# A change to a kernel

A Trainium2 kernel in Tile. Each change is traced through the code before it is run; then its result is given, and at the end why.

## The inputs

From the reference program:

~~~python
D_MODEL = 1024
BATCH = 1
SEQ = 512
DEPTH = 1
HEAD_DIM = 64
N_HEADS_DSA = 8
N_HEADS_MOBA = 8
N_IDX_HEADS = 4
IDX_DIM = 64
DSA_TOPK = 256
MOBA_BLOCK = 256
MOBA_TOPK = 3
N_BUCKETS = 32
MAX_DISTANCE = 128
D_FF = 2816
Q_BLOCK = 128
MOBA_Q_CHUNK = 32
EPS = 1e-6
W_DSA = N_HEADS_DSA * HEAD_DIM
W_MOBA = N_HEADS_MOBA * HEAD_DIM
W_IDX_Q = N_IDX_HEADS * IDX_DIM
SPLIT_SIZES = (W_DSA, W_DSA, W_DSA, W_MOBA, W_MOBA, W_MOBA, W_IDX_Q, IDX_DIM, N_IDX_HEADS, 2 * D_MODEL)
SPLIT_POINTS = tuple(int(v) for v in np.cumsum(SPLIT_SIZES)[:-1])
D_IN = int(sum(SPLIT_SIZES))
kernel_name = 'hybrid_dsa_moba_gated_macaron'
_drawn_inputs = setup_inputs
def setup_inputs(seed: int = 0) -> dict:
    key = jax.random.key(seed)
    ks = jax.random.split(key, 20)
    f32 = jnp.float32
    L = DEPTH
    def dense(k, shape):
        return jax.random.normal(k, shape, f32) * (shape[-2] ** -0.5)
    def gain(k, shape):
        return 1.0 + 0.02 * jax.random.normal(k, shape, f32)
    return {
        'x': jax.random.normal(ks[0], (BATCH, SEQ, D_MODEL), f32),
        'ffn1_norm': gain(ks[1], (L, D_MODEL)),
        'ffn1_w_gu': dense(ks[2], (L, D_MODEL, 2 * D_FF)),
        'ffn1_w_down': dense(ks[3], (L, D_FF, D_MODEL)),
        'mix_norm': gain(ks[4], (L, D_MODEL)),
        'w_in': dense(ks[5], (L, D_MODEL, D_IN)),
        'b_gate': 0.1 * jax.random.normal(ks[6], (L, 2 * D_MODEL), f32),
        'q_norm_dsa': gain(ks[7], (L, HEAD_DIM)),
        'k_norm_dsa': gain(ks[8], (L, HEAD_DIM)),
        'q_norm_moba': gain(ks[9], (L, HEAD_DIM)),
        'k_norm_moba': gain(ks[10], (L, HEAD_DIM)),
        'w_branch_dsa': dense(ks[11], (L, W_DSA, D_MODEL)),
        'w_branch_moba': dense(ks[12], (L, W_MOBA, D_MODEL)),
        'w_out': dense(ks[13], (L, D_MODEL, D_MODEL)),
        'ffn2_norm': gain(ks[14], (L, D_MODEL)),
        'ffn2_w_gu': dense(ks[15], (L, D_MODEL, 2 * D_FF)),
        'ffn2_w_down': dense(ks[16], (L, D_FF, D_MODEL)),
        'rel_bias': 0.1 * jax.random.normal(ks[17], (N_BUCKETS, N_HEADS_DSA + N_HEADS_MOBA), f32),
    }
def setup_inputs(seed=0):
    import zlib
    import numpy as np
    out = dict(_drawn_inputs(seed))
    spreads = {}
    factors = {'ffn1_norm': 4.873,
     'mix_norm': 5.413,
     'b_gate': 8.0,
     'q_norm_dsa': 8.0,
     'k_norm_dsa': 8.0,
     'q_norm_moba': 8.0,
     'k_norm_moba': 8.0,
     'ffn2_norm': 7.302,
     'rel_bias': 5.91}
    for name, (base, spread) in spreads.items():
        noise = np.random.default_rng([zlib.crc32(name.encode()), seed]).standard_normal(out[name].shape)
        drawn = base * np.exp(spread * noise) if base else spread * noise
        out[name] = __import__('jax').numpy.asarray(drawn.astype(out[name].dtype))
    for name, factor in factors.items():
        out[name] = (out[name] * factor).astype(out[name].dtype)
    return out
~~~

## The kernel

This version passes the check below.

~~~python
import math
from contextlib import ExitStack
import numpy as np
import concourse.bass as bass
import concourse.tile as tile
from concourse import mybir
from concourse._compat import with_exitstack
from concourse.masks import make_identity
F32 = mybir.dt.float32
F32R = mybir.dt.float32r
AF = mybir.ActivationFunctionType
ALU = mybir.AluOpType
P = 128
S = 512
D = 1024
F = 2816
DH = 64
NB = 32
TOPK = 128
EPS = 1e-6
BIG = 1e30
NQ = S // P
KD = D // P
NF = F // P
TMPS, RAWS = 8, 2
AHEAD_A, AHEAD_B, GATES, GATES_B = 14, 14, 7, 3
PIN = (0, 20, 28, 31)
LAG = 11
LAG_Q = 4
SPIN = 10
HURRY = 200
EVERY = 2
C_QA, C_KA, C_VA, C_QB, C_KB, C_VB, C_QI, C_KI, C_G = 0, 512, 1024, 1536, 2048, 2560, 3072, 3328, 3396
U_QA, U_KA, U_QB, U_KB, U_QI, U_KI, U_G = 0, 4, 8, 12, 16, 18, 19
NOSYNC = mybir.DependencyInfo(mybir.DependencyClass.NoSync, mybir.DependencyReason.DATA)
def f32(ap):
    return ap.bitcast(F32)
@with_exitstack
def block_kernel(ctx, tc, x, gains, wgu1, wd1, w_in, w_v, wb_a, wb_b, w_out, wgu2, wd2, rel_bias, onehot, out):
    nc = tc.nc
    def pool(name, bufs=1, **kw):
        return ctx.enter_context(tc.tile_pool(name=name, bufs=bufs, **kw))
    cp = pool("const")
    sb = pool("sb")
    ps = pool("ps", space=bass.MemoryType.PSUM)
    dr = pool("dr", space=bass.MemoryType.DRAM)
    uid = [0]
    group = {"kind": None, "ops": [], "load": None}
    def table_op(kind, *a, **k):
        def after(prior, make):
            op = make()
            for x in prior:
                tc.add_manual_dep(op.ins, x.ins.name, NOSYNC, reason="table set")
            return op
        if group["kind"] != kind:
            prior, group["kind"], group["ops"], group["load"] = group["ops"][-16:], kind, [], None
            group["load"] = after(prior, lambda: nc.scalar.preload_act_table_set(kind))
        op = after([group["load"]], lambda: nc.scalar.activation(*a, **k))
        group["ops"].append(op)
        return op
    def sigmoid(*a, **k):
        table_op("sigmoid_and_others", *a, AF.Sigmoid, **k)
    def log_exp(out, src, fn, **k):
        table_op("natural_log_exp_and_others", out, src, fn, **k)
    ctx.enter_context(tc.manual_schedule(engines={mybir.EngineType.PE}))
    def T(tag, bufs, shape=(P, S), dt=F32, p=sb):
        uid[0] += 1
        return p.tile(list(shape), dt, tag=tag, name=f"{tag}{uid[0]}", bufs=bufs)
    def tmp(dt=F32):
        return T("tmp", TMPS, (P, S), dt)
    def mmps():
        return T("mm", 3, p=ps)
    def sps():
        return T("s", 2, p=ps)
    def tps():
        return T("pt", 2, p=ps)
    def wtiles(n):
        return (T(t, b, (P, 1024), dt)[:, 0:n] for t, b, dt in (("raw", RAWS, F32), ("whi", 3, F32R), ("wlo", 3, F32R)))
    def wsplit(raw, hi, lo, eng=nc.gpsimd):
        nc.scalar.activation(hi, raw, AF.Copy)
        eng.tensor_sub(lo, raw, f32(hi))
    def wunit(src):
        raw, hi, lo = wtiles(src.shape[1])
        nc.sync.dma_start(raw, src)
        wsplit(raw, hi, lo)
        return tuple(a.rearrange("p (k c) -> p k c", c=P) for a in (hi, lo))
    def mm3(pt, wh, wl, xh, xl, start, stop):
        nc.tensor.matmul(pt, wh, xh, start=start, stop=False)
        nc.tensor.matmul(pt, wh, xl, start=False, stop=False)
        nc.tensor.matmul(pt, wl, xh, start=False, stop=stop)
    def run(gen):
        for _ in gen:
            pass
    def together(gens):
        for _ in zip(*gens):
            pass
        for g in gens:
            run(g)
    def mmk(pt, w, xs):
        wh, wl = w
        n = wh.shape[1]
        for k in range(n):
            mm3(pt, wh[:, k, :], wl[:, k, :], xs[k][0], xs[k][1], k == 0, k == n - 1)
            yield
    def pair_a():
        return T("a", 16, (P, S), F32R), T("a", 16, (P, S), F32R)
    def split(dst, src):
        hi, lo = dst
        nc.scalar.activation(hi, src, AF.Copy)
        nc.vector.tensor_sub(lo, src, f32(hi))
        return dst
    HALF = (slice(0, DH), slice(DH, P))
    ident = cp.tile([P, P], F32, name="ident")
    make_identity(nc, ident)
    onesd = cp.tile([P, P], F32, name="onesd")
    nc.gpsimd.memset(onesd, 1.0 / D)
    bd = cp.tile([P, P], F32R, name="bd")
    nc.gpsimd.memset(f32(bd), 0.0)
    nc.gpsimd.memset(f32(bd)[0:DH, 0:DH], 1.0 / DH)
    nc.gpsimd.memset(f32(bd)[DH:P, DH:P], 1.0 / DH)
    idle = tmp()[:, 0:P]
    nc.vector.memset(idle, 0.0)
    warm = T("o", 1, p=ps)
    for _ in range(SPIN):
        nc.tensor.matmul(warm[:, 0:P], idle, idle, start=True, stop=True)
    G_N1, G_MIX, G_N2, G_BG, G_QA, G_KA, G_QB, G_KB = 0, 8, 16, 24, 40, 41, 42, 43
    gT = cp.tile([P, 44], F32, name="gT")
    nc.scalar.dma_start(gT, gains)
    epst = cp.tile([P, 1], F32, name="epst")
    nc.gpsimd.memset(epst, EPS)
    gqk = cp.tile([P, 4], F32, name="gqk")
    for i, f in enumerate((-0.125, -0.5, -0.125, -0.5)):
        nc.gpsimd.tensor_scalar(gqk[:, i:i + 1], gT[:, G_QA + i:G_QA + i + 1], f, None, op0=ALU.mult)
    def blocks(a):
        return a.rearrange("p (t c) -> p t c", c=P)
    def rev(a):
        o = a[:, P - 1:P]
        return bass.AP(o.tensor, o.offset, [list(o.ap[0]), [P, NQ], [-1, P]])
    def gcol(i):
        return gT[:, i:i + 1]
    h = [cp.tile([P, S], F32, name=f"h{c}") for c in range(KD)]
    def scaled(c, g0, src):
        xh = T("x", 16, (P, S), F32R)
        xl = T("x", 16, (P, S), F32R)
        g = gcol(g0 + c)
        nc.scalar.activation(xh, src, AF.Copy, scale=g)
        nc.vector.scalar_tensor_tensor(xl, src, g, f32(xh), op0=ALU.mult, op1=ALU.subtract)
        return xh, xl
    def squares(c, ssum):
        if c == 0:
            nc.scalar.activation(ssum, h[c], AF.Square)
        else:
            sq = tmp()
            nc.scalar.activation(sq, h[c], AF.Square)
            nc.vector.tensor_add(ssum, ssum, sq)
    def norm_tile(c, g0, ssum):
        x2 = scaled(c, g0, h[c])
        squares(c, ssum)
        return x2
    def rsqrt_parts(v):
        y, b = tmp(), tmp()
        log_exp(y, v, AF.Ln, bias=epst)
        log_exp(y, y, AF.Exp, scale=-0.5)
        nc.scalar.activation(b, y, AF.Square)
        nc.vector.scalar_tensor_tensor(b, v, EPS, b, op0=ALU.add, op1=ALU.mult)
        return y, b
    def norm_r(ssum):
        p = tps()
        nc.tensor.matmul(p, onesd, ssum, start=True, stop=True)
        y, b = rsqrt_parts(p)
        r = T("R", 1)
        nc.vector.tensor_scalar(y, y, -0.5, None, op0=ALU.mult)
        nc.vector.scalar_tensor_tensor(r, b, -3.0, y, op0=ALU.add, op1=ALU.mult)
        return r
    PARTS = ((0, 8), (8, 8), (16, 6))
    whole, halves = (slice(0, S),), (slice(0, S // 2), slice(S // 2, S))
    def ffn(xs, wgu, wd, after, lead, halves=whole):
        tiles = []
        begun = [0]
        def start():
            f = begun[0]
            if f < NF:
                begun[0] += 1
                for pt, u in ((mmps(), f), (sps(), NF + f)):
                    tiles.append((pt, mmk(pt, wunit(wgu[u]), xs)))
        r = lead(tiles, start, begun)
        for f0, nf in PARTS:
            acts = []
            for f in range(f0, f0 + nf):
                if begun[0] <= f:
                    start()
                if f in hooks:
                    hooks.pop(f)()
                (pg, gg), (pu, gu) = tiles.pop(0), tiles.pop(0)
                run(gg)
                run(gu)
                g1, s, u1 = tmp(), tmp(), tmp()
                nc.vector.tensor_mul(g1, pg, r)
                sigmoid(s, g1)
                nc.vector.tensor_mul(u1, pu, r)
                nc.vector.tensor_mul(g1, g1, s)
                nc.vector.tensor_mul(u1, g1, u1)
                acts.append(split(pair_a(), u1))
            last = f0 + nf == NF
            for c in range(KD):
                w = wunit(wd[c][:, f0 * P:(f0 + nf) * P])
                for b in halves if last and c == KD - 1 else whole:
                    pd = mmps()[:, b]
                    run(mmk(pd, w, [[a[:, b] for a in x] for x in acts]))
                    nc.vector.scalar_tensor_tensor(h[c][:, b], pd, 0.5, h[c][:, b], op0=ALU.mult, op1=ALU.add)
                    if last:
                        after(c, b)
    xs1 = []
    ss1 = T("os", 1)
    def lead1(tiles, start, begun):
        ws = []
        for k in range(KD):
            nc.sync.dma_start(h[k], x[k * P:(k + 1) * P, :])
            if k % 2 == 0:
                pieces = [a.rearrange("p (k u c) -> p k u c", k=2, c=P) for a in wtiles(1024)]
            raw, hi, lo = (a[:, k % 2] for a in pieces)
            for i in range(2):
                nc.sync.dma_start(raw[:, 2 * i:2 * i + 2],
                                  wgu1[i * NF:i * NF + 2, :, k * P:(k + 1) * P].rearrange("u p c -> p u c"))
            ws.append((raw, hi, lo))
        pts = [f() for f in (mmps, mmps, sps, sps)]
        for k, (raw, hi, lo) in enumerate(ws):
            wsplit(raw, hi, lo, nc.vector)
            xs1.append(scaled(k, G_N1, h[k]))
            squares(k, ss1)
            if k == KD - 1:
                r = norm_r(ss1)
            for u, pt in enumerate(pts):
                mm3(pt, hi[:, u], lo[:, u], *xs1[k], k == 0, k == KD - 1)
        for u in (0, 2, 1, 3):
            tiles.append((pts[u], ()))
        begun[0] = 2
        start()
        return r
    tab = cp.tile([NB + 1, 16], F32, name="tab")
    nc.gpsimd.memset(tab, BIG)
    fd = dr.tile([16, 640], F32, name="fd")
    ohs = []
    def load_tables():
        nc.sync.dma_start(tab[0:NB, :], rel_bias)
        for i in range(2):
            ohs.append(tmp()[0:NB + 1, 0:320])
            nc.sync.dma_start(ohs[i], onehot[:, i * 320:(i + 1) * 320])
        nc.scalar.activation(tab[0:NB, :], tab[0:NB, :], AF.Copy, scale=-1.0)
    def make_tables():
        for i in range(2):
            p = tps()
            nc.tensor.matmul(p[0:16, 0:320], tab, ohs[i], start=True, stop=True)
            frev = tmp()[0:16, 0:320]
            nc.vector.tensor_copy(frev, p[0:16, 0:320])
            nc.sync.dma_start(fd[:, i * 320:(i + 1) * 320], frev)
    hooks = {4: load_tables, 6: make_tables}
    def bias_tile(hd):
        t = T("bias", 2)
        f0 = fd[hd:hd + 1, 0:S]
        nc.sync.dma_start(t, bass.AP(f0.tensor, f0.offset, [[1, P], [1, S]]))
        return t
    us = []
    ss2 = T("os", 1)
    ffn(xs1, wgu1, wd1, lambda c, b: us.append(norm_tile(c, G_MIX, ss2)), lead1)
    steps = [0]
    late = []
    def later(n, fn):
        late.append((steps[0] + n, fn))
    def tick():
        steps[0] += 1
        for x in [x for x in late if x[0] <= steps[0]]:
            late.remove(x)
            x[1]()
    def flush():
        while late:
            late.pop(0)[1]()
    def unit(src, xs, post):
        p = mmps()
        for _ in mmk(p, wunit(src), xs):
            tick()
            yield
        post(p)
    def proj(u, post):
        return unit(w_in[u], us, post)
    def ki_post(p):
        kx = tmp()
        nc.vector.tensor_mul(kx, p, r2)
        for b in HALF:
            nc.scalar.activation(ki[0][b, :], kx[0:DH, :], AF.Copy)
        for b in HALF:
            nc.vector.tensor_sub(ki[1][b, :], kx[0:DH, :], f32(ki[0])[0:DH, :])
        wx = tmp()
        nc.scalar.activation(blocks(wx)[DH:DH + 4], rev(kx)[DH:DH + 4], AF.Copy, scale=0.5)
        def tok():
            p = tps()
            for t in range(NQ):
                nc.tensor.transpose(p[:, t * 4:(t + 1) * 4], wx[DH:DH + 4, t * P:(t + 1) * P],
                                    ident[DH:DH + 4, DH:DH + 4])
            nc.vector.tensor_copy(wtok.rearrange("p t c -> p (t c)"), p[:, 0:16])
        later(9, tok)
    def qi_post(p):
        qx = tmp()
        nc.vector.tensor_mul(blocks(qx), rev(p), rev(r2))
        for e, b in enumerate(HALF):
            q = T("a", 16, (P, S), F32R)
            nc.scalar.activation(q[b, :], qx[b, :], AF.Copy)
            nc.vector.tensor_sub(q[HALF[1 - e], :], qx[b, :], f32(q)[b, :])
            qi.append(q)
    def q_post(p, gain, dst):
        sq = tmp()
        nc.scalar.activation(blocks(sq), rev(p), AF.Square)
        q = T("q", 2, (P, 2, S), F32R)
        for e, h1 in enumerate(HALF):
            h2, g = HALF[1 - e], gain[h1]
            nc.scalar.activation(blocks(q[h1, e, :]), rev(p)[h1], AF.Copy, scale=g)
            nc.vector.scalar_tensor_tensor(blocks(q[h2, e, :]), rev(p)[h1], g, blocks(f32(q)[h1, e, :]),
                                           op0=ALU.mult, op1=ALU.subtract)
        def norm():
            pv = tps()[:, 0:2 * NQ]
            for t in range(NQ):
                nc.tensor.matmul(pv[:, 2 * t:2 * t + 2], sq[:, t * P:(t + 1) * P], f32(bd)[:, 0:P:DH],
                                 start=True, stop=True)
            w, y, b, f, inv = (a for a in T("fq", 3, (P, 5, 2 * NQ)).rearrange("p n c -> n p c"))
            nc.vector.tensor_mul(w, pv, r2q[:, 1])
            log_exp(y, w, AF.Ln, bias=epst)
            log_exp(y, y, AF.Exp, scale=-0.5)
            nc.vector.scalar_tensor_tensor(b, w, EPS, y, op0=ALU.add, op1=ALU.mult)
            nc.vector.tensor_mul(b, b, y)
            nc.vector.scalar_tensor_tensor(b, b, -3.0, y, op0=ALU.add, op1=ALU.mult)
            nc.vector.scalar_tensor_tensor(f, b, -0.5, r2q[:, 0], op0=ALU.mult, op1=ALU.mult)
            nc.vector.reciprocal(inv, f)
            dst.extend([q, f, inv])
        later(LAG_Q, norm)
    def k_post(p, gain, dst):
        k1 = tmp()
        nc.vector.tensor_mul(k1, p, r2)
        sq = tmp()
        sh, sl = tmp(F32R), tmp(F32R)
        nc.scalar.activation(sh, k1, AF.Square)
        nc.gpsimd.tensor_mul(sq, k1, k1)
        nc.gpsimd.tensor_sub(sl, sq, f32(sh))
        def norm():
            p2 = mmps()
            nc.tensor.matmul(p2, bd, sh, start=True, stop=False)
            nc.tensor.matmul(p2, bd, sl, start=False, stop=True)
            y, b = rsqrt_parts(p2)
            nc.vector.scalar_tensor_tensor(b, b, -3.0, y, op0=ALU.add, op1=ALU.mult)
            nc.vector.tensor_mul(y, k1, b)
            k, low = T("k", 2, (P, 2, S), F32R), T("kl", 2, (P, S), F32R)
            for e, h1 in enumerate(HALF):
                g = gain[h1]
                for h2 in HALF[e], HALF[1 - e]:
                    nc.scalar.activation(k[h2, e, :], y[h1, :], AF.Copy, scale=g)
                nc.vector.scalar_tensor_tensor(low[h1, :], y[h1, :], g, f32(k)[h1, e, :],
                                               op0=ALU.mult, op1=ALU.subtract)
            dst.extend([k, low])
        later(LAG, norm)
    def v_units(br, j, dsts, bank=mmps):
        vs = []
        def post(t, p):
            for e, v in enumerate(vs):
                src = p[:, e * P:(e + 1) * P].rearrange("p (e d) -> p e d", e=2)
                nc.scalar.activation(v[:, t, :, 0, :], src, AF.Copy, scale=r2T[:, t:t + 1])
                nc.vector.scalar_tensor_tensor(v[:, t, :, 1, :], src, r2T[:, t:t + 1], f32(v)[:, t, :, 0, :],
                                               op0=ALU.mult, op1=ALU.subtract)
        ws = [wunit(w_v[4 * br + 2 * j + i]) for i in range(2)]
        wh, wl = ([a.rearrange("p k c -> p (k c)").rearrange("p (k c) -> p k c", k=4)[:, k] for a in w for k in range(4)]
                  for w in zip(*ws))
        for t in range(NQ):
            if t % 2 == 0:
                p = bank()
            o = p[:, (t % 2) * 256:(t % 2 + 1) * 256]
            b = slice(t * P, (t + 1) * P)
            for k in range(KD):
                mm3(o, us[k][0][:, b], us[k][1][:, b], wh[k], wl[k], k == 0, k == KD - 1)
                if k % 2:
                    tick()
                    yield
            if t == 1:
                vs.extend(T("v", 3, (P, NQ, 2, 2, DH), F32R) for _ in dsts)
                for v, dst in zip(vs, dsts):
                    dst.append(v.rearrange("p t e s d -> p t e (s d)"))
            if t % 2:
                post(t - 1, p[:, 0:256])
                post(t, o)
    def qk_units(br, pr, q, k):
        u = (U_QA, U_QB)[br] + pr
        g = 2 * br
        return [proj(u + 4, lambda p: k_post(p, gqk[:, g + 1:g + 2], k)),
                proj(u, lambda p: q_post(p, gqk[:, g:g + 1], q))]
    ki = [T("a", 16, (P, S), F32R) for _ in range(2)]
    qi = []
    wtok = cp.tile([P, NQ, 4], F32, name="wtok")
    WOFF = (0, 0, 256, 640)
    work = cp.tile([P, 1152], F32, name="work")
    def score(qt, hd):
        W = P * (qt + 1)
        acc = work[:, WOFF[qt]:WOFF[qt] + W]
        b = HALF[hd % 2]
        q = qi[hd][:, qt * P:(qt + 1) * P]
        p = sps()
        nc.tensor.matmul(p[:, 0:W], q, ki[0][:, 0:W], start=True, stop=False)
        nc.tensor.matmul(p[:, 0:W], q[b], ki[1][b, 0:W], start=False, stop=True)
        rl = tmp()
        with tc.high_priority(HURRY):
            nc.scalar.activation(rl[:, 0:W], p[:, 0:W], AF.Relu, scale=0.125)
        wc = wtok[:, qt, hd:hd + 1]
        if hd == 0:
            nc.vector.tensor_scalar(acc, rl[:, 0:W], wc, None, op0=ALU.mult)
        else:
            nc.vector.scalar_tensor_tensor(acc, rl[:, 0:W], wc, acc, op0=ALU.mult, op1=ALU.add)
        if hd == 3:
            dg = acc[:, qt * P:W]
            nc.gpsimd.affine_select(out=dg, in_=dg, pattern=[[-1, P]], compare_op=ALU.is_ge, fill=-3e38,
                                    base=P - 1, channel_multiplier=-1)
    def topk(qt):
        W = P * (qt + 1)
        acc = work[:, WOFF[qt]:WOFF[qt] + W]
        for i in range(TOPK // 8):
            m8 = T("m8", 4, (P, 8))
            op = nc.vector.max(out=m8, in_=acc)
            if i == 0:
                tc.add_manual_dep(op.ins, sums[PIN[qt]].ins.name, NOSYNC, reason="after the attention's own steps")
            nc.vector.match_replace(out=acc, in_to_replace=m8, in_values=acc, imm_value=-2e38)
        nc.vector.tensor_scalar(acc, acc, -2e38, BIG, op0=ALU.not_equal, op1=ALU.mult)
    PTW = 1664
    pts = [[cp.tile([P, PTW], F32R, name=f"pt{i}{j}") for j in range(2)] for i in range(2)]
    for i in range(2):
        for j in range(2):
            nc.gpsimd.memset(f32(pts[i][j])[:, 1408:1536], 0.0)
    sums = {}
    def attention(br, pairs, outs, extra):
        sel = br == 0
        bias, prob, tms, osum = {}, {}, {}, {}
        def table(hd):
            if hd < 8:
                bias[hd] = bias_tile(br * 8 + hd)
        def rows(qt):
            return T(f"l{qt}", 1, (P, P * (qt + 1)))
        def addend(i):
            if i < 32:
                hd, qt = divmod(i, 4)
                W = P * (qt + 1)
                inv = pairs[hd // 2][0][2][:, 2 * qt + hd % 2:2 * qt + hd % 2 + 1]
                tms[i] = rows(qt)
                b = bias[hd][:, S - W:S]
                if sel and qt:
                    nc.vector.scalar_tensor_tensor(tms[i], b, inv, work[:, WOFF[qt]:WOFF[qt] + W],
                                                   op0=ALU.mult, op1=ALU.add)
                else:
                    nc.gpsimd.tensor_scalar(tms[i], b, inv, None, op0=ALU.mult)
        def logits(i):
            if i >= 32:
                return
            hd, qt = divmod(i, 4)
            if qt == 1:
                table(hd + 1)
            e = hd % 2
            b = HALF[e]
            (q, f, _), (k, kl), _ = pairs[hd // 2]
            W = P * (qt + 1)
            N = max(W, 256)
            p = sps()
            qb = q[:, e, qt * P:(qt + 1) * P]
            nc.tensor.matmul(p[:, 0:N], qb, k[:, e, 0:N], start=True, stop=False)
            nc.tensor.matmul(p[:, 0:N], qb[b], kl[b, 0:N], start=False, stop=True)
            addend(i + 1)
            pe = tms.pop(i)
            st = T("st", 8, (P, 4))
            with tc.high_priority(HURRY):
                sums[i] = nc.vector.tensor_tensor_reduce(
                    out=pe, in0=p[:, 0:W], in1=pe, scale=f[:, 2 * qt + e:2 * qt + e + 1], scalar=3e38, op0=ALU.add, op1=ALU.min, accum_out=st[:, 0:1])
                log_exp(pe, pe, AF.Exp, bias=st[:, 0:1], scale=-1.0, accum_out=st[:, 1:2])
                nc.vector.reciprocal(st[:, 2:3], st[:, 1:2])
                nc.vector.tensor_scalar(pe, pe, st[:, 2:3], None, op0=ALU.mult)
            prob[i] = pe
        def turn(i):
            hd, qt = divmod(i, 4)
            pe = prob.pop(i)
            pp = tps()
            for kt in range(qt + 1):
                nc.tensor.transpose(pp[:, kt * P:(kt + 1) * P], pe[:, kt * P:(kt + 1) * P], ident)
            def dst(a):
                o = a[:, qt * P + P - 1:qt * P + P]
                return bass.AP(o.tensor, o.offset, [list(o.ap[0]), [384, qt + 1], [-1, P]])
            src = pp[:, 0:(qt + 1) * P].rearrange("p (k c) -> p k c", c=P)
            pth, ptl = pts[hd % 2]
            nc.scalar.activation(dst(pth), src, AF.Copy)
            nc.vector.tensor_sub(dst(ptl), src, dst(f32(pth)))
        def values(hd):
            e = hd % 2
            v = pairs[hd // 2][2][0]
            pth, ptl = pts[hd % 2]
            po = T("o", 1, p=ps)
            for kt in range(NQ):
                q0 = min(kt, 2) * P
                c = 384 * kt + q0
                nc.tensor.matmul(po[:, q0:S], v[:, kt, e, :], pth[:, c:c + S - q0], start=kt == 0, stop=False)
                nc.tensor.matmul(po[:, q0:S], v[:, kt, e, :], ptl[:, c:c + S - q0], start=False, stop=kt == NQ - 1)
            if e == 0:
                osum[0] = T("os", 1)
            ot = tmp()
            with tc.high_priority(HURRY):
                nc.scalar.activation(ot[0:DH, :], po[DH:P, :], AF.Copy)
                nc.vector.tensor_add(osum[0][e * DH:(e + 1) * DH, :], po[0:DH, :], ot[0:DH, :])
            if e == 1:
                outs.append(split(pair_a(), osum[0]))
        table(0)
        addend(0)
        logits(0)
        yield 2
        logits(1)
        yield 1
        for i in range(32):
            logits(i + 2)
            yield 1
            turn(i)
            yield 1
            if i % 4 == 1 and i > 4:
                values(i // 4 - 1)
            if extra and i % EVERY == 0:
                extra.pop(0)()
            yield 1
        yield 3
        values(7)
    def weave(att, filler, ahead):
        for _ in range(ahead):
            next(filler, None)
        for n in att:
            for _ in range(n):
                next(filler, None)
    def chain(units):
        for u in units:
            yield from u
    open_q = {}
    def gate(gi, keep):
        def post(p):
            if gi in (3, 4):
                g1 = T("kl", 2)
            elif gi in (5, 6) and gi < GATES:
                g1 = open_q.setdefault(0, T("q", 2, (P, 2, S)) if gi == 5 else None)[:, gi - 5, :]
            else:
                g1 = tmp()
            nc.vector.tensor_mul(g1, p, r2)
            keep[gi] = g1
        return proj(U_G + gi, post)
    def branch(wb, c, o, post):
        return unit(wb[c], o, post)
    def opened(gi):
        g1 = gates.pop(gi)
        sigmoid(g1, g1, bias=gcol(G_BG + gi))
        return g1
    moba, dsa = ([([], [], []) for _ in range(4)] for _ in range(2))
    def qk(br, pr):
        return qk_units(br, pr, *(dsa, moba)[br][pr][0:2])
    def vv(br, j, **kw):
        return v_units(br, j, [a[2] for a in (dsa, moba)[br][2 * j:2 * j + 2]], **kw)
    ps3 = [mmps() for _ in range(2)]
    together([mmk(p, wunit(w_in[U_QB + 4 * i]), us) for i, p in enumerate(ps3)])
    v0 = vv(1, 0, bank=sps)
    next(v0)
    r2 = norm_r(ss2)
    for _ in range(6):
        next(v0)
    p = tps()
    r2r = tmp()
    nc.scalar.activation(blocks(r2r)[0:1], rev(r2)[0:1], AF.Copy)
    for i, a in enumerate((r2, r2r)):
        for t in range(NQ):
            nc.tensor.transpose(p[:, i * NQ + t:i * NQ + t + 1], a[0:1, t * P:(t + 1) * P], ident[0:1, 0:1])
    r2T = cp.tile([P, NQ], F32, name="r2T")
    nc.vector.tensor_copy(r2T, p[:, 0:NQ])
    r2q = cp.tile([P, 2, 2 * NQ], F32, name="r2q")
    for e in range(2):
        nc.vector.tensor_copy(r2q[:, 0, e:2 * NQ:2], p[:, NQ:2 * NQ])
    nc.vector.tensor_mul(r2q[:, 1], r2q[:, 0], r2q[:, 0])
    q_post(ps3[0], gqk[:, 2:3], moba[0][0])
    k_post(ps3[1], gqk[:, 3:4], moba[0][1])
    run(v0)
    for u, post in ((U_KI, ki_post), (U_QI, qi_post), (U_QI + 1, qi_post)):
        run(proj(u, post))
    ob, oa = [], []
    extra = [lambda qt=qt, hd=hd: score(qt, hd) for qt in range(1, NQ) for hd in range(4)]
    gates = {}
    fill = chain(qk(1, 1) + qk(1, 2) + [vv(1, 1)] + qk(1, 3) + [gate(KD + c, gates) for c in range(GATES_B)]
                 + qk(0, 0) + [vv(0, 0)])
    weave(attention(1, moba, ob, extra), fill, AHEAD_B)
    run(fill)
    for qt in range(1, NQ):
        topk(qt)
    mixb = [T("a", 16) for _ in range(KD)]
    for c in range(KD):
        if c + GATES_B < KD:
            run(gate(KD + c + GATES_B, gates))
        g1 = opened(KD + c)
        run(branch(wb_b, c, ob, lambda p: nc.vector.tensor_mul(mixb[c], p, g1)))
    fill = chain(qk(0, 1) + qk(0, 2) + [vv(0, 1)] + qk(0, 3) + [gate(c, gates) for c in range(GATES)])
    weave(attention(0, dsa, oa, []), fill, AHEAD_A)
    run(fill)
    flush()
    mixed = []
    for c in range(KD):
        if c + GATES < KD:
            run(gate(c + GATES, gates))
        g1 = opened(c)
        ma = tmp()
        run(branch(wb_a, c, oa, lambda p: nc.vector.tensor_mul(ma, p, g1)))
        nc.vector.tensor_add(ma, ma, mixb[c])
        if c < 3:
            m = T("kqk"[c], 2, (P, 2, S), F32R)
            dst = m[:, 0, :], m[:, 1, :]
        else:
            dst = pair_a()
        mixed.append(split(dst, ma))
    ss3 = T("os", 1)
    xs2 = []
    def wout_post(c, p):
        nc.vector.tensor_add(h[c], p, h[c])
        xs2.append(norm_tile(c, G_N2, ss3))
    ps2 = [mmps() for _ in range(2)]
    together([mmk(p, wunit(w_out[c]), mixed) for c, p in enumerate(ps2)])
    for c, p in enumerate(ps2):
        wout_post(c, p)
    for c in range(2, KD):
        run(unit(w_out[c], mixed, lambda p: wout_post(c, p)))
    def lead2(tiles, start, begun):
        start()
        together([t[1] for t in tiles])
        start()
        next(tiles[2][1])
        return norm_r(ss3)
    def emit(c, b):
        nc.sync.dma_start(out[c * P:(c + 1) * P, b], h[c][:, b])
    ffn(xs2, wgu2, wd2, emit, lead2, halves)
def _onehot():
    i = np.arange(640)
    d = 511 - i
    df = np.maximum(d, 1).astype(np.float32)
    large = 16 + (np.log(df / np.float32(16)) / np.float32(math.log(8)) * np.float32(16)).astype(np.int32)
    b = np.where(d < 16, d, np.minimum(large, NB - 1))
    b = np.where(d < 0, NB, b)
    return (np.arange(NB + 1)[:, None] == b[None, :]).astype(np.float32)
def _units(w, cols=None, n=P):
    cols = range(0, w.shape[1], n) if cols is None else cols
    return np.stack([w[:, c:c + n].reshape(-1, P, n).transpose(1, 0, 2).reshape(P, -1) for c in cols])
def kernel(**inputs):
    import concourse.bacc as bacc
    from concourse.bass_utils import run_bass_kernel_spmd
    nc = bacc.Bacc("TRN2", target_bir_lowering=False, num_devices=1)
    arrays, args = {}, []
    def add(name, a):
        a = np.ascontiguousarray(a)
        arrays[f"in_{name}_dram"] = a
        args.append(nc.dram_tensor(f"in_{name}_dram", a.shape, mybir.dt.from_np(a.dtype), kind="ExternalInput").ap())
    w = {n: np.asarray(a)[0] for n, a in inputs.items() if n != "rel_bias"}
    gains = [w[n].reshape(-1, P) for n in ("ffn1_norm", "mix_norm", "ffn2_norm", "b_gate")]
    gains += [np.tile(w[n], 2)[None] for n in ("q_norm_dsa", "k_norm_dsa", "q_norm_moba", "k_norm_moba")]
    add("x", w["x"].T)
    add("gains", np.concatenate(gains).T)
    add("ffn1_w_gu", _units(w["ffn1_w_gu"]))
    add("ffn1_w_down", _units(w["ffn1_w_down"]))
    add("w_in", _units(w["w_in"], [c + P * i for c, n in ((C_QA, 4), (C_KA, 4), (C_QB, 4), (C_KB, 4), (C_QI, 2),
                                                          (C_KI, 1), (C_G, 16)) for i in range(n)]))
    add("w_v", np.concatenate([_units(w["w_in"][r:r + S], [c], 256) for c0 in (C_VA, C_VB) for c in (c0, c0 + 256)
                               for r in (0, S)]))
    for name in ("w_branch_dsa", "w_branch_moba", "w_out", "ffn2_w_gu", "ffn2_w_down"):
        add(name, _units(w[name]))
    add("rel_bias", inputs["rel_bias"])
    add("onehot", _onehot())
    o = nc.dram_tensor("out_0_dram", (D, S), F32, kind="ExternalOutput").ap()
    with tile.TileContext(nc) as tc:
        block_kernel(tc, *args, o)
    r = run_bass_kernel_spmd(nc, [arrays], core_ids=[0])
    return np.ascontiguousarray(r.results[0]["out_0_dram"].T)[None]
~~~

## The check

Each version is built for the chip and then run in the instruction-level simulator with its race detector on. The run must end, and the outputs must be finite and agree with the reference within bounds. A version can fail by a data race, a semaphore race, a deadlock, NaN or inf, wrong values, a read of memory that it has not written, or a refusal by the build. The simulator fills memory that was never written with NaN and refuses most reads of bytes that still belong to an earlier tile. Tile gives a tile its slot at its first write; tiles of one tag take their slots in the order in which the code first writes them, while other ready work may be reordered; a deadlock over slots is found when the kernel is built. The race detector takes semaphore waits and drains, with what follows from them, as order. Queue order serves between TensorE's matmuls and transposes, except in the row-tile case below; on another engine it does not order a compute instruction's write after an earlier compute instruction's read, whatever the distance. It also counts as data races, when nothing orders them, two engines on one PSUM bank and 32-partition quadrant, reads included; two matmuls from different row tiles of one tiling mode into one bank and quadrant; and two Pool instructions in which different Q7 cores both read or both write the same 16 partitions, the cores being counted from each operand's start partition. A wait on an engine's compute instruction covers its earlier compute instructions. Most reads of SBUF or PSUM bytes last written under another tensor's name are refused, padding included.

## Change 1, to the kernel above

~~~diff
--- before.py
+++ after.py
@@ -22,7 +22,7 @@
 NQ = S // P
 KD = D // P
 NF = F // P
-TMPS, RAWS = 8, 2
+TMPS, RAWS = 7, 2
 AHEAD_A, AHEAD_B, GATES, GATES_B = 14, 14, 7, 3
 PIN = (0, 20, 28, 31)
 LAG = 11
~~~

### Trace

1. The diff has one hunk: `TMPS, RAWS = 8, 2` becomes `7, 2`. It touches only tag "tmp" in SBUF, tiles of `(P, S)` 4-byte elements. Slots go from 8 to 7, freeing 2 KiB per partition. No PSUM bank, shape, index or other tag moves.

2. Space shrinks, and no operand changes engine or memory. What remains is liveness. A tmp slot is held from first write to last accessor, tmp tiles take slots in code order, and PE order is fixed by `manual_schedule`. A deadlock needs a new tmp whose slot can be freed only by work that waits for that same tmp.

3. First FFN: `g1, s, u1` hold 3. At f = 4 `load_tables` adds two `ohs`, held until f = 6, so f = 4 and 5 reach 5. `make_tables` adds `frev` while the `ohs` die. `norm_r` uses y and b. At most 5 of 7.

4. Before the moba attention: `q_post` leaves sq. `k_post` writes k1, sh, sq, sl, a peak of 5. Steps stand at 7, so the q norm comes at 11 and the k norm at 18. `ki_post` leaves wx until `tok`, beside one qx. This closes under 7.

5. Moba filler, counted in `next` calls. qk(1,1) is 1-16, qk(1,2) 17-32, vv(1,1) 33-48, qk(1,3) 49-64, gates 8, 9, 10 are 65-88, qk(0,0) 89-104, vv(0,0) 105-120. A post runs at the start of the next unit, so the gate posts fall at 73, 81 and 89. Those three are plain `tmp()` and live until `opened`, after the attention.

6. `k_post` of qk(0,0) runs at 97. Three gates plus k1, sh, sq, sl make exactly 7. The GpSimd subtract frees sq at once, leaving 6. `q_post` at 105 adds its sq, making 7. The k norm (`LAG` 11, the first tick inside call 97) is at 107 and the q norm (`LAG_Q` 4) at 108.

7. What does the attention run in that window? Calls before its loop are 14+2+1 = 17, and trip i uses 17+3i+1 to 17+3i+3. For i = 29 these are 105, 106 and 107. Between 106 and 107 the test `i % 4 == 1 and i > 4` fires `values(6)`, whose `ot = tmp()` is an eighth live tile in code order. The old count of 8 fitted exactly; now `ot` must wait.

8. Is that wait a cycle? The gates cannot leave, but sh and sl end with the two `bd` matmuls of the k norm at 107. From `values(6)` on, PE work before them is its own matmuls and the vv(0,0) matmuls of call 107. The former write `po`, whose previous use ended with values(5). The latter use `us` and weights already split, in a bank taken at 105. None reads `ot`.

9. The norm's `p2 = mmps()` needs one of 3 "mm" slots. vv holds one; the k and q units' banks are freed by k1 and sq, both written before `ot` in tmp order, and by q, which takes a "q" slot and does not read `ot`. sh and sl also precede `ot`. So PE reaches the `bd` matmuls, both slots return, `ot` is written, and the add into `osum[0]` frees it. The next user of tag "o" is values(7), later on PE.

10. After that y and b follow `ot` in tag order: gates 3, k1, q's sq, `ot`, y make 7, and b gets the slot that `ot` leaves. The add that frees `ot` needs only `po` and the "os" tile. Step 7's excess is therefore delay, not a cycle.

11. Scores: `extra` has 12 entries at even i, ending at i = 22, call 86 at the latest, with at most two gates beside rl. Earlier `k_post` calls stand without gates: at most 5 or so.

12. Branch loop: 3 gates plus one new make 4. DSA attention: gates 0-2 are tmp, 3 and 4 use "kl", 5 and 6 use "q". qk(0,3)'s norms run at 67 and 68, before gate 0's post at 73. Final loop: gates 0, 1, 2, 7 plus `ma` make 5. w_out and the second FFN need at most 3.

13. Partly written tmps (wx rows 64-67, r2r row 0, rl[0:W]) are read only where written, whatever slot they land in. Tile adds the release waits on reuse, so no new race.

14. Weighing: the riskiest access is `ot` of `values(6)`, closed by `nc.tensor.matmul(p2, bd, sl, ...)`, which frees slots without needing `ot`. The remaining risk is a scheduler that will not pass the blocked copy. Forecast: it builds and passes.

Verdict before the run: it passes the check (chance of passing: 77 in 100).

### Result

The version passed the check.

## Why change 1 passed

A near version deadlocked:

~~~text
DeadlockException: Deadlock detected!
Tile tmp766_4244 (needed by I-4247, InstTensorTensor from kernel.py::342) is waiting for a slot of tag 'tmp' of pool 'sb' (bufs=6); all of that tag's slots are held by tmp701_3963, tmp722_4051, tmp742_4146, tmp763_4240, tmp764_4242, tmp765_4243.
Tile bias977_5256 (needed by I-5257, InstDMACopy from kernel.py::261) is waiting for a slot of tag 'bias' of pool 'sb' (bufs=2); all of that tag's slots are held by bias935_5086, bias940_5107.
Tile whi873_4725 (needed by I-4728, InstActivation from kernel.py::80) is waiting for a slot of tag 'whi' of pool 'sb' (bufs=3); all of that tag's slots are held by whi784_4326, whi787_4332, whi868_4690.
[cut]
~~~

From that version to this one:

~~~diff
--- before.py
+++ after.py
@@ -23,5 +23,5 @@
 KD = D // P
 NF = F // P
-TMPS, RAWS = 6, 3
+TMPS, RAWS = 7, 2
 AHEAD_A, AHEAD_B, GATES, GATES_B = 14, 14, 7, 3
 PIN = (0, 20, 28, 31)
~~~

The tightest place is the `k_post` of `qk(0, 0)` in the moba filler. The gates from `gate(KD + c, gates) for c in range(GATES_B)` hold three tmp slots until `opened`, after that attention. `k_post` then needs `k1`, `sh`, `sq` and `sl` together, because `nc.gpsimd.tensor_sub(sl, sq, f32(sh))` first writes `sl` while it reads `sq` and `sh`, and `norm` reads `k1` later. That is 3 + 4 = 7, so `TMPS` = 7 fits exactly.

The near run had `bufs=6`. The listed holders `tmp701`, `tmp722` and `tmp742` are likely the three gates, and `tmp763`, `tmp764` and `tmp765` are `k1`, `sq` and `sh`. `tmp766`, needed by I-4247, is `sl`. Counting from tmp763_4240, the multiply, square, second multiply and subtract put I-4247 on that subtract. It waits for a slot that only its own completion or later work can free. The seventh slot breaks this. The `bias` and `whi` waits are likely knock-on effects. `RAWS` also differs, but no "raw" tile appears in the printed part of the message.

The eighth tile in code order, `ot` of `values(6)`, only waits: the two `bd` matmuls free `sh` and `sl` without it. The rules come from the Tile slot rule in the check and from the message.

On a chip. No chip run of this version is shown, and a pass in the simulator leaves that open.

The trace in hindsight. The forecast was right. Step 6 decided it: "Three gates plus k1, sh, sq, sl make exactly 7", which recounts as 3 + 4. It did not say that these seven cannot be reduced, since one instruction reads `sq` and `sh` and writes `sl`; the near deadlock at six shows it. Steps 7 to 10 recount correctly: `values(6)` falls between calls 106 and 107, and the `bd` matmuls come at 107. The pass settles the doubt in step 14 about a scheduler stuck behind the blocked copy. Step 14 picked `ot` as riskiest, though the `sl` write has no slack at all. Step 11's "at most 5 or so" was an estimate.

To carry over. When a pool tag loses slots, find the instruction whose first write needs a slot while its inputs and longer-lived tiles of that tag still hold theirs. That count is a hard floor where those longer-lived tiles cannot be released without that write, whereas a tile beyond it is safe if earlier tiles can be released without it.
